# A change to a kernel

A Trainium2 kernel in raw Bass. Each change is traced through the code before it is run; then its result is given, and at the end why.

## The inputs

From the reference program:

~~~python
D_MODEL = 1024
BATCH = 1
SEQ = 512
DEPTH = 1
CTX_LEN = 256
GRID_W = 64
GDN_HEADS = 4
GDN_HEAD_DIM = 128
GDN_WIDTH = GDN_HEADS * GDN_HEAD_DIM
CONV_W = 5
CHUNK = 64
ROPE_BASE = 10000.0
NA_HEADS = 8
NA_HEAD_DIM = 64
NA_WIDTH = NA_HEADS * NA_HEAD_DIM
NA_ROWS = 8
NA_COLS = 16
MIX_WIDTH = GDN_WIDTH + NA_WIDTH
IN_COLS = 4 * GDN_WIDTH + 4 * GDN_HEADS + 3 * NA_WIDTH
N_EXPERTS = 16
CAPACITY_FACTOR = 2
D_EXPERT = 1024
EPS = 1e-6
DEPTH_2 = 2
N_META = 16
D_MIX = D_MODEL
D_POOL = D_MIX // 4
D_CONV = D_MIX // 4
D_RET = D_MIX - D_POOL - D_CONV
POOL_WINDOWS = (2, 4, 8, 16)
N_POOL_GROUPS = len(POOL_WINDOWS)
POOL_GROUP = D_POOL // N_POOL_GROUPS
CONV_WIDTH = 31
RET_HEADS = 4
RET_HEAD_DIM = D_RET // RET_HEADS
D_FF = ((8 * D_MODEL // 3 + 63) // 64) * 64
D_IN = D_POOL + 2 * D_CONV + 4 * D_RET
DEEPNORM_ALPHA = (2.0 * DEPTH_2) ** 0.25
DEEPNORM_BETA = (8.0 * DEPTH_2) ** -0.25
LN_EPS = 1e-5
_drawn_inputs = setup_inputs
def setup_inputs(seed=0):
    out = dict(first_inputs(seed))
    for name, value in second_inputs(seed + 1).items():
        if name != "x":
            out[name + "_2"] = value
    return out
def setup_inputs(seed=0):
    import zlib
    import numpy as np
    out = dict(_drawn_inputs(seed))
    spreads = {}
    factors = {'b_mod': 3.33,
     'norm_ffn': 2.715,
     'a_log': 3.447,
     'gdn_norm': 3.768,
     'na_rpb': 8.0,
     'pool_scale_2': 5.206,
     'conv_db_2': 8.0,
     'conv_ln_g_2': 6.159,
     'conv_ln_b_2': 8.0,
     'ret_gn_g_2': 5.336}
    for name, (base, spread) in spreads.items():
        noise = np.random.default_rng([zlib.crc32(name.encode()), seed]).standard_normal(out[name].shape)
        drawn = base * np.exp(spread * noise) if base else spread * noise
        out[name] = __import__('jax').numpy.asarray(drawn.astype(out[name].dtype))
    for name, factor in factors.items():
        out[name] = (out[name] * factor).astype(out[name].dtype)
    return out
~~~

## The kernel

This version passes the check below. Parts that the changes do not touch are left out, as marked.

~~~python
import numpy as np
import concourse.bass as bass
from concourse import mybir
from contextlib import ExitStack
F32 = mybir.dt.float32
F32R = mybir.dt.float32r
U32 = mybir.dt.uint32
ALU = mybir.AluOpType
ACT = mybir.ActivationFunctionType
AX = mybir.AxisListType
P = 128
D = 1024
DK = D // P
T, TC = 512, 256
TT, TCT, NT = T // P, TC // P, (T + TC) // P
HG, DH = 4, 128
# ... lines 17 to 27 left out
SLOT = 4096
RING = 6
RING1 = 3
NE, CAP = 16, 64
NL, NMETA = 2, 16
L = T + NMETA
LH = L // 2
# ... lines 35 to 41 left out
HALF = SLOT // 2
CW = 31
RH, RD = 4, 128
# ... lines 45 to 103 left out
        for half in range(2):
# ... lines 105 to 109 left out
        for half in range(2):
# ... lines 111 to 114 left out
    out, at = {}, 0
# ... lines 116 to 121 left out
        self.arena, self.at, self.end, self.base = arena, start, end, base
    def take(self, *shape):
        n = int(np.prod(shape))
        assert self.at + n <= self.end, (self.at, n, self.end)
        v = self.arena[:, self.at - self.base:self.at - self.base + n]
        self.at += n
        if len(shape) == 2:
            v = v.rearrange("p (a b) -> p a b", a=shape[0])
        elif len(shape) == 3:
            v = v.rearrange("p (a b c) -> p a b c", a=shape[0], b=shape[1])
        return v
# ... lines 133 to 140 left out
        at = sorted(s.num for s in self.held)
# ... lines 142 to 154 left out
def build(nc, A, out):
    with ExitStack() as ctx:
        def sem(name):
            return ctx.enter_context(nc.semaphore(name))
        TOTAL = 53100
        arena_at = -(-nc.sbuf_base // 32) * 32
        arena = nc.alloc_sbuf_tensor_at("arena", [P, TOTAL], F32, offset=arena_at)
        PS = ctx.enter_context(nc.psum_tensor("PS", [P, 8, 512], F32))
# ... lines 163 to 177 left out
def first_block(E):
    nc, A, arena, PS, slots = (E[k] for k in ("nc", "A", "arena", "PS", "slots"))
    sem = PhaseSems(nc)
# ... lines 181 to 184 left out
    B.at = RING * SLOT + HT_AT
    C = {k: tab[:, a:a + n] for k, (a, n) in o1.items()}
# ... lines 187 to 192 left out
    B.at = ht_at + DK * NT * P
# ... lines 194 to 222 left out
    S = Map(arena, RING1 * SLOT, RING * SLOT)
# ... lines 224 to 229 left out
    R = Map(arena, rest_at, E["TOTAL"])
# ... lines 231 to 233 left out
    part = Map(arena, rest_at + 2 * SLOT, E["TOTAL"]).take(2, 512)
# ... lines 235 to 249 left out
    OUTROW = [None, None, GT1, SH2, A2, GT2]
    XORD = [2, 3, 4, 5, 0, 1]
# ... lines 252 to 280 left out
    def squares(act, a, b):
        for t in range(a, b):
            nc.scalar.drain()
            nc.scalar.activation(xsq, xin[:, (t - TCT) % NT, :], ACT.Square, accum_out=ss[:, t:t + 1])
        nc.scalar.drain().then_inc(sq_done, 1)
# ... lines 286 to 294 left out
        nc.vector.tensor_tensor(dg[:, a:b, :], over(C["ident"], b - a), spread(rstd[:, a:b], P), ALU.mult).then_inc(dg_sb, 1)
# ... lines 296 to 409 left out
def attention(E, V):
    nc, A, arena, PS, slots = (E[k] for k in ("nc", "A", "arena", "PS", "slots"))
    sem = V["sem"]
    used, C, yT, sm = E["used"], V["C"], V["yT"], V["sm"]
# ... lines 414 to 416 left out
    R = Map(arena, V["rest_at"], E["TOTAL"])
# ... lines 418 to 421 left out
    S = Map(arena, V["ctx_at"] + SLOT, RING * SLOT)
    BIASN, SCN = 2, 3
    W = TC + KEYS
    bias = S.take(BIASN, 2 * W)
# ... lines 426 to 439 left out
    OUTROW, part, part_late, sel, nffn, shT, a1T = (V[k] for k in ("OUTROW", "part", "part_late", "sel", "nffn", "shT", "a1T"))
    mod_ps, mod_sb, part_sb, m_used, tab_in, nffn_in = (V[k] for k in ("mod_ps", "mod_sb", "part_sb", "m_used", "tab_in", "nffn_in"))
    squares, root, diagonal, turned_half, XORD = (V[k] for k in ("squares", "root", "diagonal", "turned_half", "XORD"))
# ... lines 443 to 464 left out
        return nc.scalar.activation(o, i, ACT.Identity, bias=shT[:, k, x:x + 1], scale=a1T[:, k, x:x + 1])
# ... lines 466 to 481 left out
        u, half = TT + c, int(done is tr_a)
# ... lines 483 to 488 left out
    with nc.Block("na_project") as block:
# ... lines 490 to 506 left out
        def _(pe):
            def mod_row(g):
                first, second = mod_step(g)
# ... lines 510 to 516 left out
            def mod_piece(g):
                first, second = mod_step(g)
# ... lines 519 to 597 left out
        def _(dve):
# ... lines 599 to 611 left out
            for g in range(len(groups)):
# ... lines 613 to 621 left out
                first, second = mod_step(g)
# ... lines 623 to 675 left out
    sem = attend_sem
# ... lines 677 to 692 left out
    with nc.Block("na_attend") as block:
        @block.sync
        def _(sp):
            V["sem"].clear(sp)
# ... lines 697 to 735 left out
                            last = nc.tensor.transpose(turned(e)[:, t * P:(t + 1) * P], sc[:, j % SCN, e * W + t * P:e * W + (t + 1) * P], C["ident"])
# ... lines 737 to 756 left out
        def _(dve):
            for i in range(N + LAG + 2):
                if i < N:
# ... lines 760 to 763 left out
                    for e in range(2):
                        nc.vector.tensor_tensor_reduce(out=sc[:, i % SCN, e * W:(e + 1) * W], in0=scores(i, e), in1=bias[:, i % BIASN, e * W:(e + 1) * W],
                                                       scale=-1.0, scalar=3e38, op0=ALU.add, op1=ALU.min,
                                                       accum_out=nmx[:, 2 * (i % 4) + e:2 * (i % 4) + e + 1]).then_inc(sc_neg, 1)
# ... lines 768 to 825 left out
    V["sem"].release()
# ... lines 827 to 832 left out
def delta_rule(E, V):
    nc, A, arena, PS, slots = (E[k] for k in ("nc", "A", "arena", "PS", "slots"))
    sem = PhaseSems(nc)
    used, C, yT, sm = E["used"], V["C"], V["yT"], V["sm"]
# ... lines 837 to 840 left out
    R = Map(arena, V["rest_at"], E["TOTAL"])
    ktok, qT, kT = R.take(NT, 512), R.take(HG, T), R.take(HG, NT * P)
    sq = R.take(2, 512)
    S = Map(arena, RING1 * SLOT, RING * SLOT)
# ... lines 845 to 863 left out
        sem(x) for x in ("tk_ps", "tk_sb", "sq_sb", "ss_sb", "nrm_ready", "nrm_sqrt", "tok_ready", "pad_zero"))
# ... lines 865 to 946 left out
    (d_ps, ad_ps, kk_ps, lt_ps, a_ps, x_ps, xt_ps, ks_ps, qk_ps, qs_ps, vn_ps, o_ps, ds_ps) = ([sem(f"{x}{d}") for d in range(2)] for x in (
        "d_ps", "ad_ps", "kk_ps", "lt_ps", "a_ps", "x_ps", "xt_ps", "ks_ps", "qk_psd", "qs_ps", "vn_ps", "o_psd", "ds_ps"))
# ... lines 949 to 1031 left out
                nc.tensor.matmul(dst, C["ident"][r, r], C["ident"][r, r], start=True, stop=False)
# ... lines 1033 to 1073 left out
    def query_squares(act, t):
        for h in range(HG):
            last = nc.scalar.activation(abT[:, h * P:(h + 1) * P], qtok[:, t, h * P:(h + 1) * P], ACT.Square,
                                        accum_out=q_squares[:, 4 * t + h:4 * t + h + 1])
# ... lines 1078 to 1133 left out
                        last = nc.tensor.transpose(PS[:, 4 + u % 4, m * P:(m + 1) * P], src, C["ident"])
# ... lines 1135 to 1532 left out
                    last = nc.tensor.transpose(PS[:, FBANK[t], h * P:(h + 1) * P], o_at[t][:, h * P:(h + 1) * P], C["ident"])
# ... lines 1534 to 1648 left out
def experts(E, V):
    nc, A, arena, PS, slots = (E[k] for k in ("nc", "A", "arena", "PS", "slots"))
    sem = PhaseSems(nc)
    used, arrived, C, yT, sm = E["used"], E["arrived"], V["C"], V["yT"], V["sm"]
    GT1, A2, SH2, GT2 = V["GT1"], V["A2"], V["SH2"], V["GT2"]
    chunk_wait = V["chunk_wait"]
    R = Map(arena, V["rest_at"], E["TOTAL"])
    x1, h2 = R.take(TT, D), R.take(TT, D)
    rounded, yT_at = V["rounded"], V["rest_at"] - DK * T
    def plain(name, at, *shape):
        n = int(np.prod(shape))
        return nc.alloc_sbuf_tensor_at(name, [P, n], F32, offset=E["arena_at"] + 4 * at)[:, :].rearrange("p (a n) -> p a n", a=shape[0])
    ht_end = V["ht_at"] + DK * NT * P
    S = Map(arena, -(-(RING * SLOT + sum(offsets(table1())[0]["fold"])) // 8) * 8, ht_end)
    pieces = [S.take(DK // 2, 512) for _ in range(3)] + [yT[:, 4:DK, :]]
    y_hi, y_lo = (rounded(f"out_y_{x}", S.at + (2 * i - 6) * HALF // 2, DK, 2 * P) for i, x in enumerate(("hi", "lo")))
# ... lines 1665 to 1700 left out
        sem(x) for x in ("ht_ps", "ht_sb", "lg_ps", "lg_ready", "aff_e", "aff_done", "aft_ps", "aft_sb", "code_done",
                         "ct_ps", "code_zero"))
    def load_expert_chunk(sp, n, s):
        sp.dma_start(slots[s], A["wts"][bass.ds(W1N + RING * n + s, 1), :, :].rearrange("a p n -> (a p) n")).then_inc(arrived[s], 16)
    with nc.Block("route") as block:
# ... lines 1706 to 1764 left out
                        last = nc.tensor.transpose(PS[:, 4 * half + t, i * P:(i + 1) * P], h2[:, t, k * P:(k + 1) * P], C["ident"])
# ... lines 1766 to 1797 left out
                last = nc.tensor.transpose(PS[0:NE, 5, t * P:(t + 1) * P], aff[:, t, :], C["ident"])
            last.then_inc(aft_ps, 1)
            for _ in range(15):
                nc.tensor.matmul(PS[:, 7, :], C["ident"], h2T[:, 0, :], start=True, stop=True)
            pe.wait_ge(code_done, 1)
            for t in range(TT):
                last = nc.tensor.transpose(PS[:, 6, t * P:(t + 1) * P], code[:, t * P:(t + 1) * P], C["ident"])
            last.then_inc(ct_ps, 1)
        @block.scalar
        def _(act):
            def squares(n):
                act.wait_ge(x1_done, n + 1)
                nc.scalar.activation(sqs, x1[:, YORD[n], :], ACT.Square, accum_out=ss[:, n:n + 1])
                nc.scalar.drain().then_inc(ss_done, 1)
# ... lines 1812 to 1822 left out
            for hf in range(OUTC):
                for x in range(4):
                    nc.scalar.activation(out_part(out_hi[hf], x), out_raw(hf, x), ACT.Copy).then_inc(oh_a, 1)
                nc.scalar.activation(of_tile(y_hi, 1 - hf), of_tile(yT, 1 - hf), ACT.Copy).then_inc(yh_a, 1)
# ... lines 1827 to 1842 left out
        def _(dve):
# ... lines 1844 to 1867 left out
            def tile_low(t):
                dve.wait_ge(yh_a, 2 - t)
                nc.vector.tensor_tensor(of_tile(y_lo, t), of_tile(yT, t), of_tile(y_hi, t).bitcast(F32), ALU.subtract).then_inc(yl_v, 1)
# ... lines 1871 to 1916 left out
    xe_ps, xe_v, xe_a, gu_ps, hs_sb, hid_sb, hd_ps, hd_v, hd_a, ye_ps, ye_sb, cb_ps, cb_sb = (sem(x) for x in (
        "xe_ps", "xe_v", "xe_a", "gu_ps", "hs_sb", "hid_sb", "hd_ps", "hd_v", "hd_a", "ye_ps", "ye_sb", "cb_ps", "cb_sb"))
    gu_mid, ye_mid, oh_sb = sem("gu_mid"), sem("ye_mid"), sem("oh_sb")
    ow_sb, wt_ps, wc_sb = sem("ow_sb"), sem("wt_ps"), sem("wc_sb")
    yh_sb, yl_sb = sem("yh_sb"), sem("yl_sb")
    NP = NE // 2
    CBANK = (0, 1, 6, 7)
# ... lines 1924 to 1936 stand in the diff
    shift, total, mean, scale, low_term = (S0.take(TT) for _ in range(5))
    S0.at = -(-S0.at // 8) * 8
# ... lines 1939 to 1945 stand in the diff
        body(0)
        with eng.Fori(1, NP - 1) as i:
            body(i)
        body(NP - 1, last=True)
    with nc.Block("experts") as block:
        @block.sync
        def _(sp):
            def gate_up_used(i, s):
                sp.wait_ge(gu_ps if s % 2 else gu_mid, 4 * i + (s // 2 + 1))
            def first_round(i, s):
                if s < 2:
                    sp.wait_ge(gu_ps if s % 2 else gu_mid, 4 * i)
                else:
                    sp.wait_ge(ye_ps if s % 2 else ye_mid, 2 * i - (2 - s // 2))
                load_expert_chunk(sp, 2 * i, s)
            def second_round(i, slots_of):
# ... lines 1962 to 1967 stand in the diff
            for s in (RING - 2, RING - 1):
                gate_up_used(0, s)
                load_expert_chunk(sp, 2, s)
# ... lines 1971 to 1991 stand in the diff
            pool.wait_ge(ye_ps, 2 * NP)
            nc.gpsimd.tensor_copy(res[:, :, 0:NMETA], meta_turned)
        @block.tensor
        def _(pe):
# ... lines 1996 to 2007 left out
            def gate_up(i, j):
                for half in range(2):
                    for k in range(DK):
# ... lines 2011 to 2019 left out
                        if k % 4 == 3:
                            last.then_inc(gu_ps if k > 3 else gu_mid, 1)
# ... lines 2022 to 2034 left out
                    last = nc.tensor.transpose(PS[:, 2, t * P:(t + 1) * P], ow[:, t, :], C["ident"])
# ... lines 2036 to 2041 left out
                        last = nc.tensor.transpose(PS[:, 6 + half, f * P:(f + 1) * P], hid[:, c:c + P], C["ident"])
# ... lines 2043 to 2055 left out
            def turned_meta():
                pe.wait_ge(mt_nz, 1)
                for k in range(DK):
                    last = nc.tensor.transpose(PS[:, 3, k * NMETA:(k + 1) * NMETA], meta[:, k * P:(k + 1) * P], C["ident"][0:NMETA, 0:NMETA])
                last.then_inc(mt_ps, 1)
# ... lines 2061 to 2091 left out
                if last:
                    turned_meta()
                down(i, last)
            gather(0)
# ... lines 2096 to 2105 stand in the diff
            def second_rows(i):
# ... lines 2107 to 2112 stand in the diff
                        act.wait_ge(gu_ps, 4 * i + (2 * j + half + 1))
# ... lines 2114 to 2140 stand in the diff
                nc.scalar.activation(scale[:, 2 * n:2 * n + 2], scale[:, 2 * n:2 * n + 2], ACT.Sqrt).then_inc(sd_sb, 1)
            def first_split(x):
                act.wait_ge(arrived[0], 16 * (base[0] + NE + 1))
                at = slice(x * D, (x + 1) * D)
# ... lines 2145 to 2150 stand in the diff
            squares(1, 1)
            squares(1, 2)
            deviation(0)
            squares(1, 3)
            deviation(1)
        @block.vector
        def _(dve):
# ... lines 2158 to 2177 left out
            def combined(i, cs=range(2 * TT)):
                for c in cs:
                    t, half = divmod(c, 2)
                    dve.wait_ge(cb_ps, 8 * i + (c + 1))
# ... lines 2182 to 2187 stand in the diff
                for j in range(2):
                    (a, b) = OWN[j]
                    for half in range(2):
                        lo, hi = half * 512, (half + 1) * 512
                        dve.wait_ge(hs_sb, 4 * i + (2 * j + half + 1))
# ... lines 2193 to 2201 stand in the diff
                turned_weights(i)
                if last:
                    meta_features()
                for half in range(2):
# ... lines 2206 to 2214 stand in the diff
            def low_rows(i, half):
# ... lines 2216 to 2238 stand in the diff
                nc.vector.scalar_tensor_tensor(total, total, 1.0 / D, shift, ALU.mult, ALU.add)
                nc.vector.drain()
                nc.vector.tensor_tensor(total, total, total, ALU.mult)
            def normed(n):
                two = slice(2 * n, 2 * n + 2)
                dve.wait_ge(wq_sb, TT + 2 * n + 2)
                nc.vector.tensor_tensor(scale[:, two], w_sq[:, 0, two], w_sq[:, 1, two], ALU.add)
                nc.vector.tensor_tensor(low_term[:, two], x_sq[:, 0, two], x_sq[:, 1, two], ALU.add)
# ... lines 2247 to 2254 left out
                for t in (2 * n, 2 * n + 1):
                    nc.vector.tensor_scalar(xw[:, t, :], xw[:, t, :], mean[:, t:t + 1], scale[:, t:t + 1], ALU.subtract, ALU.mult).then_inc(nz_sb, 1)
            def meta_normed():
                dve.wait_ge(meta_in, 16)
                dve.wait_ge(xe_ps, 2 * NP)
                nc.vector.reduce_sum(meta_sum, meta, AX.X)
                nc.vector.drain()
                nc.vector.tensor_scalar(meta_mean, meta_sum, 1.0 / D, None, ALU.mult)
                nc.vector.drain()
                nc.vector.tensor_scalar(meta, meta, meta_mean, None, ALU.subtract)
                nc.vector.drain()
                nc.vector.tensor_tensor_reduce(out=xw[0:NMETA, 0, :], in0=meta, in1=meta, scale=1.0, scalar=0.0, op0=ALU.mult, op1=ALU.add, accum_out=meta_sq)
                nc.vector.drain()
                nc.vector.tensor_scalar(meta_scale, meta_sq, 1.0 / D, LN_EPS, ALU.mult, ALU.add).then_inc(mt_va, 1)
                dve.wait_ge(mt_sd, 1)
                nc.vector.reciprocal(meta_scale, meta_scale)
                nc.vector.drain()
# ... lines 2272 to 2278 stand in the diff
                nc.vector.tensor_tensor(to, to, spread(lnin[:, DK:], NMETA), ALU.add).then_inc(mt_sb, 1)
            nc.vector.drain().then_inc(cb_sb, 4)
            first_rows(0)
            each_pair(dve, pair)
# ... lines 2283 to 2288 left out
CSIZE, PIECES, FIRST_ITEM = [], [], []
# ... lines 2290 to 2292 left out
    at = 0
# ... lines 2294 to 2309 left out
for kind in ("ffn", "mixer", "ffn"):
# ... lines 2311 to 2327 left out
S_MIX = S_FFN
# ... lines 2329 to 2332 left out
PARS, NPAR = offsets({k: np.zeros((1, n)) for k, n in [
    ("ln_g", 24), ("ln_b", 24), ("pool_scale", 2), ("conv_db", 2), ("conv_g", 2), ("conv_b", 2), ("gn", 4), ("dw", 2 * CW),
    ("pool_w", 2 * P), ("pw", 2 * 256)]})
def second_block(E):
    nc, A, PS, arrived = (E[k] for k in ("nc", "A", "PS", "arrived"))
# ... lines 2338 to 2340 left out
    sem = E["sem"]
    o2, n2 = offsets(table2())
    B, tab, res, lnin = E["high_map"], E["tab2"], E["res"], E["lnin"]
    C = {k: tab[:, a:a + n] for k, (a, n) in o2.items()}
# ... lines 2345 to 2349 left out
    B.at = -(-B.at // 8) * 8
    h_at = B.at
    B.take(2, DK, L)
    h_hi, h_lo = f32r("h_hi", h_at, DK, L), f32r("h_lo", h_at + DK * L, DK, L)
    par = B.take(NPAR)
    pr = {k: par[:, a:a + n] for k, (a, n) in PARS.items()}
    B.at = -(-B.at // 8) * 8
# ... lines 2357 to 2365 left out
    QN = L // 4
# ... lines 2367 to 2376 left out
    qT, kT, sg, v = M3.take(RH, L), M3.take(RH, L), M3.take(RH, L), M3.take(5, 512)
# ... lines 2378 to 2382 left out
    y_hi, y_lo = h_hi, h_lo
    def halves(ap):
        return ap.rearrange("p (a n) -> p a n", a=2)
    def bank(b, h=None):
        return PS[:, b:b + 2, 0:LH] if h is None else PS[:, b + h, 0:LH]
    def final(l, w):
        return l == NL - 1 and w == 1
    def toks(ap, fin):
        return ap[:, NMETA:] if fin else halves(ap)
    def sums(b, fin):
        return PS[:, b, :] if fin else bank(b)
    def part(ap, h):
        return ap if h is None else ap[:, h * LH:(h + 1) * LH]
    class Sig:
        def __init__(self, name, per, first=0, held=None):
# ... lines 2398 to 2401 left out
        def __init__(self, name, per, first=0):
# ... lines 2403 to 2409 left out
    NU_LN = len(UNITS)
# ... lines 2411 to 2443 left out
    def quads(b, at, x, first, last, mean="mean_d", js=range(4)):
        for j in js:
            mm = nc.tensor.matmul(PS[32 * j:32 * j + 32, b, at:at + QN], C[mean][:, 0:32], x[:, j * QN:(j + 1) * QN], start=first, stop=last)
        return mm
    def spread_quads(b, q):
        for j in range(4):
            mm = nc.tensor.matmul(PS[:, b + j // 2, j % 2 * QN:(j % 2 + 1) * QN], C["pick"][:, j * P:(j + 1) * P], q, start=True, stop=True)
        return mm
    def spread_half(b, q, h):
        r = slice(64 * h, 64 * h + 64)
        for j in (2 * h, 2 * h + 1):
            mm = nc.tensor.matmul(PS[:, b, j % 2 * QN:(j % 2 + 1) * QN], C["pick"][r, j * P:(j + 1) * P], q[r, :], start=True, stop=True)
# ... lines 2456 to 2493 left out
        for kind, k in LN_WORK.get(at, ()):
# ... lines 2495 to 2621 left out
    def ln_act(act, l, uu, split):
        shift = ln_shift(l, uu)
# ... lines 2624 to 2686 left out
        nc.scalar.activation(ashift, shift, ACT.Copy, scale=ALPHA)
# ... lines 2688 to 2703 left out
    def first_features(dve):
        for k in range(DK):
            nc.vector.tensor_scalar(res[:, k, NMETA:], PS[:, k, :], lnin[:, k:k + 1], lnin[:, DK + k:DK + k + 1], ALU.mult, ALU.add).then_inc(ln_n.sem, 1)
        for k in range(DK):
            ln_h.wait(dve, None, 0, k + 1)
            nc.vector.tensor_tensor(h_lo[:, k, :], res[:, k, :], h_hi[:, k, :].bitcast(F32), ALU.subtract).then_inc(ln_lp.sem, 1)
# ... lines 2710 to 2714 left out
    def first_high(act):
        for k in range(DK):
            ln_n.wait(act, None, 0, k + 1)
            nc.scalar.activation(h_hi[:, k, :], res[:, k, :], ACT.Copy).then_inc(ln_h.sem, 1)
        nc.scalar.drain().then_inc(ln_h.sem, DK)
        nc.scalar.activation(ashift, lnin[:, 0:DK], ACT.Copy, scale=0.0)
    def scale_res(act, l, uu, ks=range(DK)):
        nc.scalar.drain()
        for k in ks:
            nc.scalar.activation(res[:, k, :], res[:, k, :], ACT.Identity, scale=ALPHA, bias=ashift[:, k:k + 1]).then_inc(ah_sb.sem, 1)
# ... lines 2725 to 2728 left out
    def landed(eng, l, c):
        eng.wait_ge(arrived[c % RAW], 16 * (base + c // RAW + 1) if l is None else
                    l * (16 * LAYC // RAW) + 16 * (base + c // RAW + 1))
    def piece(i):
        c, at, n, e, x = PIECES[i % NS]
# ... lines 2734 to 2742 left out
        c, raw, hi, _ = piece(i)
# ... lines 2744 to 2755 left out
        _, raw, hi, lo = piece(i)
# ... lines 2757 to 2765 left out
        _, raw, hi, lo = piece(i)
# ... lines 2767 to 2773 left out
        c, at, _, _, _ = PIECES[FIRST_ITEM[f]]
        return c, [slots[c % RAW][:, at + ITEM * x:at + ITEM * (x + 1)] for x in range(4)]
    def weight_sum_1(dve, l, f):
# ... lines 2777 to 2781 left out
        elif l:
# ... lines 2783 to 2797 left out
        ws_sb.wait(dve, l, 4 * f + 3)
        nc.vector.tensor_tensor(a12, a12, a11, ALU.subtract).then_inc(ws_sb.sem, 1)
    LAST_DOWN = [w * S_FFN2 + S_FFN - DK + m for w in range(2) for m in range(DK)]
# ... lines 2801 to 2806 stand in the diff
            if fin:
                mm = nc.tensor.matmul(PS[:, b, :], w[wi], x[xi][:, NMETA:], **ends)
                continue
            for h in hs:
                mm = nc.tensor.matmul(bank(b, h), w[wi], halves(x[xi])[:, h, :], **ends)
        return mm
    STACKED = ((0, 0), (0, 1))
    def first_three(pe, l, uu, i, fin=False):
        def each(z, wi, h, x, first, last):
            if fin:
                lo, hi = max(h * LH, NMETA), (h + 1) * LH
                return nc.tensor.matmul(PS[:, 2 * z, lo - NMETA:hi - NMETA], wts[z][wi][:, k * P:(k + 1) * P], x[:, lo:hi], start=first, stop=last)
            return nc.tensor.matmul(bank(2 * z, h), wts[z][wi][:, k * P:(k + 1) * P], part(x, h), start=first, stop=last)
# ... lines 2820 to 2845 left out
        hi, ends = [piece(i + z)[2] for z in range(3)], []
# ... lines 2847 to 2903 left out
    def hidden_sums_high(act, l, w, fin):
        for n, x in enumerate(SUM_ORDER):
            ks, ts = in_hidden(x, fin)
# ... lines 2907 to 2913 left out
    def hidden_sums_low(dve, l, w, fin):
        for n, x in enumerate(SUM_ORDER):
            ks, ts = in_hidden(x, fin)
# ... lines 2917 to 2923 left out
    def seven_pe(pe, l, w, g, f0, f, fin):
# ... lines 2925 to 2934 left out
        for i, (b, of) in enumerate(((x, (0, 0)), (z, (4, 0)), (x, 2), (y, 3), (x, 1), (y, 4), (x, (4, 1)))):
# ... lines 2936 to 2939 left out
            wt = [v.rearrange("p (k n) -> p k n", n=P) for v in weights(pe, l, FIRST_ITEM[s] + i)]
            for k in range(4):
                if isinstance(of, tuple):
                    ts = tokens_of(of[1], fin)
                    xs = h_hi[:, of[0] + k, ts], h_lo[:, of[0] + k, ts]
                else:
                    ks, ts = in_hidden(of, fin)
# ... lines 2947 to 2951 left out
    def ffn_pe(pe, l, w):
        i = w * S_FFN2
        fin = final(l, w)
        for g, (f0, nf) in enumerate(GROUPS):
            d0 = w * DN + g * DK
            for f in range(f0, f0 + nf):
# ... lines 2958 to 2964 left out
                for z in range(2 if f < FT - 1 else 1):
                    if (f, z) < (1, 1):
                        continue
                    wt = [x.rearrange("p (k n) -> p k n", k=DK) for x in weights(pe, l, i + z)]
# ... lines 2969 to 2978 left out
            for m, h in units:
                wt = [x.rearrange("p (f n) -> p f n", f=nf, n=P) for x in weights(pe, l, i + m)]
# ... lines 2981 to 3005 left out
        fin = final(l, w)
# ... lines 3007 to 3110 left out
        fin = final(l, w)
# ... lines 3112 to 3232 left out
    NU = len(units)
    u_ps, u_a, u_v = Sig("u_ps", NU), Sig("u_a", count["a"]), Sig("u_v", count["v"])
    def made(eng, l, kind, t):
        u_ps.wait(eng, l, place[kind, t] + 1)
    def taken(eng, l, kind, t):
        e, n = done[place[kind, t]]
        (u_a if e == "a" else u_v).wait(eng, l, n)
# ... lines 3240 to 3243 left out
    gq_sb, gv_ps, ge, gr, gi, gb_ps, gz, gy_sb = (Sig(x, RH) for x in (
        "gq_sb", "gv_ps", "ge", "gr", "gi", "gb_ps", "gz", "gy_sb"))
    vc_sb = Sig("vc_sb", 10)
    wo_ps, wo_sb = Sig("wo_ps", NU_LN), Sig("wo_sb", NU_LN)
    yh_sb, yl_p, yl_v = Sig("yh_sb", DK), Sig("yl_p", DK - 1), Sig("yl_v", 1)
    S_OUT = S_MIX + len(in_pieces)
# ... lines 3250 to 3256 left out
    OUT_BANK = [0, 4] + [0, 2] * 3
# ... lines 3258 to 3272 left out
    def mix_pe(pe, l):
        for w, (kind, t, _) in enumerate(units):
# ... lines 3275 to 3281 left out
            if (kind, t) in where:
                i, j = where[kind, t]
                if j == 0 and kind != "xp":
                    wt = weights(pe, l, S_MIX + i)
# ... lines 3286 to 3302 left out
            elif kind == "cb":
                ci.wait(pe, l, 1)
                last = spread_quads(b, mstat[2])
            elif kind == "pw":
                pw = pr["pw"].rearrange("p (k n) -> p k n", k=2)
                for x in range(2):
                    cs_sb.wait(pe, l, x + 1)
                    for h in range(2):
                        last = nc.tensor.matmul(bank(b, h), pw[:, x, t * P:(t + 1) * P], halves(acc[:, x, :])[:, h, :], start=(x == 0), stop=(x == 1))
            elif kind == "v":
                s = KEY_AT[t % 5]
                for k in range(DK):
                    for n, (wi, xi) in enumerate([(0, 0), (1, 0), (0, 1)]):
                        last = nc.tensor.matmul(PS[:, b, 0:256], (h_hi, h_lo)[xi][:, k, s:s + P],
                                                wt[wi].rearrange("p (k n) -> p k n", k=DK)[:, k, :],
                                                start=(k == 0 and n == 0), stop=(k == DK - 1 and n == 2))
# ... lines 3319 to 3325 stand in the diff
            for g, parts in enumerate(KEYS):
                if h:
                    st_sb.wait(pe, l, 4 * (h - 1) + g + 1)
                else:
                    taken(pe, l, *(("pw", 1), ("pool", 0))[g // 2])
                for i, lo, hi, c in parts:
                    s = KEY_AT[i]
                    last = nc.tensor.matmul(PS[:, g, c:c + hi - lo], kT[:, h, s:s + P], qT[:, h, lo:hi], start=True, stop=True)
                last.then_inc(st_ps.sem, 1)
        def values(h):
# ... lines 3336 to 3342 left out
            for hf in range(2):
                lo, hi = hf * LH, (hf + 1) * LH
                parts = [i for i, s in enumerate(SEEN_AT) if s < hi]
                for i in parts:
                    a = max(SEEN_AT[i], lo)
                    c = KEY_COL[i] + a - SEEN_AT[i]
                    last = nc.tensor.matmul(PS[:, 4 + hf, a - lo:LH], v[:, i, h * P:(h + 1) * P], sT[h % 2][:, c:c + hi - a],
# ... lines 3350 to 3359 left out
        def out_part(m, ks):
            wt = [x.rearrange("p (m k n) -> p m k n", m=2, k=DK)[:, m % 2] for x in weights(pe, l, S_OUT + m // 2)]
            for k in ks:
                if m < 2:
                    if k < DK - 1:
# ... lines 3365 to 3371 stand in the diff
        values(0)
        scores(2)
        taken(pe, l, "pw", 0)
# ... lines 3375 to 3398 left out
                    last.then_inc(wo_ps.sem, 1)
        for m, h in UNITS[2:]:
            wo_sb.wait(pe, l, UNITS.index((m - 2, h)) + 1 if (m - 2, h) in UNITS else m - 1)
# ... lines 3402 to 3409 stand in the diff
        scale_res(act, l, 0)
        nc.scalar.drain()
        xz_sb.wait(act, l, 1)
        for w, (kind, t, e) in enumerate(units):
# ... lines 3414 to 3421 left out
            if (kind, t) == ("g", 0):
                for x in range(2):
                    cv_sb.wait(act, l, x + 1)
                    nc.scalar.activation(halves(acc[:, x, :]), conv_acc(x), ACT.Copy).then_inc(ac_sb.sem, 1)
            if kind == "cm":
                for x in range(2):
                    cc_sb.wait(act, l, x + 1)
                    nc.scalar.activation(csq[:, x, :], acc[:, x, :], ACT.Square).then_inc(cq_sb.sem, 1)
            elif kind == "cq":
                taken(act, l, "cq", 0)
                nc.scalar.activation(mstat[2], mstat[2], ACT.Sqrt).then_inc(cr.sem, 1)
            elif kind == "cb":
                for x in range(2):
                    cn_sb.wait(act, l, x + 1)
                    nc.scalar.activation(acc[:, x, :], acc[:, x, :], ACT.Silu, scale=pr["conv_g"][:, x:x + 1], bias=pr["conv_b"][:, x:x + 1]).then_inc(cs_sb.sem, 1)
            if e != "a":
                continue
            made(act, l, kind, t)
            if kind == "xp":
                nc.scalar.activation(halves(xp[:, t, 16:]), bank(b), ACT.Copy).then_inc(u_a.sem, 1)
# ... lines 3442 to 3448 stand in the diff
                    nc.scalar.activation(v[:, t % 5, at:at + P], PS[:, b, P * x:P * x + P], ACT.Copy,
                                         accum_out=vsum[:, 2 * t + x:2 * t + x + 1])
                nc.scalar.drain().then_inc(u_a.sem, 1)
            elif kind == "pw":
                nc.scalar.activation(halves(u[:, t, 0:L]), bank(b), ACT.Copy).then_inc(u_a.sem, 1)
            else:
                nc.scalar.activation(halves(yp[:, t, :]), bank(b), ACT.Copy, scale=pr["pool_scale"][:, t:t + 1]).then_inc(u_a.sem, 1)
        def head_out(h):
# ... lines 3457 to 3459 left out
            nc.scalar.activation(halves(sq2[h % 2]), PS[:, 4:6, 0:LH], ACT.Square).then_inc(gq_sb.sem, 1)
            nc.scalar.activation(halves(qT[:, h, :]), PS[:, 4:6, 0:LH], ACT.Copy).then_inc(ro_sb.sem, 1)
        def group_root(h):
            ge.wait(act, l, h + 1)
            nc.scalar.activation(mstat[h % 2], mstat[h % 2], ACT.Sqrt).then_inc(gr.sem, 1)
        def mixed_hi(k):
            if k >= 4:
                gy_sb.wait(act, l, k - 3)
            nc.scalar.activation(y_hi[:, k, :], ymix[k], ACT.Copy).then_inc(yh_sb.sem, 1)
# ... lines 3469 to 3485 left out
    def mix_pool(pool, l):
# ... lines 3487 to 3514 left out
        def mixed_lo(k):
            yh_sb.wait(pool, l, k + 1)
            nc.gpsimd.tensor_tensor(y_lo[:, k, :], ymix[k], y_hi[:, k, :].bitcast(F32), ALU.subtract).then_inc(yl_p.sem, 1)
# ... lines 3518 to 3526 left out
    def mix_dve(dve, l):
# ... lines 3528 to 3541 left out
        def gated(t):
            taken(dve, l, "cg", t)
            nc.vector.tensor_tensor(halves(u[:, t, CW - 1:]), halves(acc[:, t, :]), bank(unit_bank("ca", t)), ALU.mult).then_inc(u_v.sem, 1)
# ... lines 3545 to 3573 left out
        for t in range(2):
            nc.vector.tensor_tensor(halves(acc[:, t, :]), halves(acc[:, t, :]), bank(b), ALU.subtract).then_inc(cc_sb.sem, 1)
# ... lines 3576 to 3582 left out
        for t in range(2):
            nc.vector.tensor_tensor(halves(acc[:, t, :]), halves(acc[:, t, :]), bank(b), ALU.mult).then_inc(cn_sb.sem, 1)
        nc.vector.drain().then_inc(u_v.sem, 1)
        def decayed(h, groups):
            span = L + P // 2 - NMETA
# ... lines 3588 to 3590 left out
            for g in groups:
                st_ps.wait(dve, l, 4 * h + g + 1)
                for i, lo, hi, c in KEYS[g]:
                    at, y = KEY_COL[i] + lo - SEEN_AT[i], lo - (SEEN_AT[i] if i else NMETA - P // 2)
# ... lines 3595 to 3600 left out
        def group_inverse(h):
            gr.wait(dve, l, h + 1)
            nc.vector.reciprocal(mstat[h % 2], mstat[h % 2]).then_inc(gi.sem, 1)
        def group_scale(h):
# ... lines 3605 to 3611 stand in the diff
        decayed(2, range(4))
        group_eps(0)
        decayed(3, range(2))
        group_inverse(0)
# ... lines 3616 to 3624 left out
        group_inverse(3)
        group_scale(3)
        yh_sb.wait(dve, l, DK)
        nc.vector.tensor_tensor(y_lo[:, DK - 1, :], ymix[DK - 1], y_hi[:, DK - 1, :].bitcast(F32), ALU.subtract).then_inc(yl_v.sem, 1)
# ... lines 3629 to 3639 stand in the diff
    def turned(t, k, b):
        s = NMETA + t * P
        return nc.tensor.transpose(PS[:, b + t, k % 4 * P:(k % 4 + 1) * P], hT[:, k, s:s + P], C["ident"])
# ... lines 3643 to 3645 left out
    with nc.Block("layers") as block:
        @block.sync
        def _(sp):
            for n in range(RAW, NL * LAYC):
# ... lines 3650 to 3653 left out
                sp.dma_start(slots[n % RAW][:, 0:sz], A["wts"][W1N + WEN + n, :, 0:sz]).then_inc(arrived[n % RAW], 16)
# ... lines 3655 to 3663 left out
        def _(pe):
# ... lines 3665 to 3670 left out
            for k in range(4):
                ln_f.wait(pe, NL - 1, 2, k + 1)
# ... lines 3673 to 3676 left out
            ln_n.wait(pe, NL - 1, 2, DK)
            for k in range(4, DK):
                ln_f.wait(pe, NL - 1, 2, k + 1)
# ... lines 3680 to 3721 left out
def lay_out_rest(f, w):
# ... lines 3723 to 3738 left out
    for l in range(NL):
        at = W1N + WEN + LAYC * l
        for kind, name in enumerate(("ffn1", "ffn2")):
# ... lines 3742 to 3758 left out
        wi = f["w_in_2"][l]
# ... lines 3760 to 3815 left out
        at = toe[:, :, NCOL * t:NCOL * (t + 1), KCOL[t]:KCOL[t] + KEYS // ROWS][:, rel]
# ... lines 3817 to 3839 left out
~~~

## The check

Each version is built for the chip and then run in the instruction-level simulator with its race detector on. The run must end, and the outputs must be finite and agree with the reference within bounds. A version can fail by a data race, a semaphore race, a deadlock, NaN or inf, wrong values, a read of memory that it has not written, or a refusal by the build. The simulator fills memory that was never written with NaN and refuses most reads of bytes that still belong to an earlier tile. The race detector takes semaphore waits and drains, with what follows from them, as order. Queue order serves between TensorE's matmuls and transposes, except in the row-tile case below; on another engine it does not order a compute instruction's write after an earlier compute instruction's read, whatever the distance. It also counts as data races, when nothing orders them, two engines on one PSUM bank and 32-partition quadrant, reads included; two matmuls from different row tiles of one tiling mode into one bank and quadrant; and two Pool instructions in which different Q7 cores both read or both write the same 16 partitions, the cores being counted from each operand's start partition. A wait on an engine's compute instruction covers its earlier compute instructions. Most reads of SBUF or PSUM bytes last written under another tensor's name are refused, padding included.

## Change 1, to the kernel above

~~~diff
--- before.py
+++ after.py
@@ -1924,13 +1924,14 @@
     LO, HI = (0, CAP), (CAP, 2 * CAP)
     GATE, UP = [HI, LO], [LO, HI]
     OWN = [LO, HI]
-    fn_in, meta_in, in_ld = sem("fn_in"), sem("meta_in"), sem("in_ld")
+    fn_in, meta_in, in_ld, id_in = sem("fn_in"), sem("meta_in"), sem("in_ld"), sem("id_in")
+    lw_in = sem("lw_in")
     mt_va, mt_sd, mt_nz, mt_ps, mt_sb = (sem(x) for x in ("mt_va", "mt_sd", "mt_nz", "mt_ps", "mt_sb"))
     xw_sb, ns_sb, xq_sb, wq_sb, va_sb, sd_sb, nz_sb, xt_ps = (sem(x) for x in (
         "xw_sb", "ns_sb", "xq_sb", "wq_sb", "va_sb", "sd_sb", "nz_sb", "xt_ps"))
     tab2, res, lnin = E["tab2"], E["res"], E["lnin"]
     xw = h2
-    fn_row = plain("fn_row", yT_at + 4 * 512, 1, D)[:, 0, :]
+    fn_row = plain("fn_row", S.at - 2 * 512, 1, D)[:, 0, :]
     meta = plain("meta_rows", yT_at + 6 * 512, 1, D)[0:NMETA, 0, :]
     S0 = Map(arena, R.at - 512, R.at)
     w_sum, x_sq, w_sq = S0.take(2, TT), S0.take(2, TT), S0.take(2, TT)
@@ -1939,7 +1940,10 @@
     meta_turned = plain("meta_turned", S0.at, DK, NMETA)
     S0.take(DK * NMETA)
     meta_sum, meta_sq, meta_mean, meta_scale = (S0.take(1)[0:NMETA] for _ in range(4))
-    spare = plain("spare", yT_at + 512, 1, 512)[:, 0, :]
+    spare = [plain(f"spare{x}", yT_at + (1 + 3 * x) * 512, 1, 512)[:, 0, :] for x in range(2)]
+    S0.at = -(-S0.at // 8) * 8
+    ident2 = plain("ident2", S0.at, 1, P)[:, 0, :]
+    S0.take(P)
     E["w_hi"], E["w_lo"] = (rounded(x, RAW * SLOT + 2 * HALF * i, 1, 2 * HALF)[:, 0, :] for i, x in enumerate(("w_hi", "w_lo")))
     E["w_h"] = E["sem"]("w_h")
     def each_pair(eng, body):
@@ -1962,6 +1966,7 @@
                 for s in slots_of:
                     gate_up_used(i, s)
                     load_expert_chunk(sp, 2 * i + 1, s)
+            sp.dma_start(fn_row, A["final_norm"].partition_broadcast(P)).then_inc(fn_in, 16)
             second_round(0, range(RING - 2))
             first_round(1, 0)
             first_round(1, 1)
@@ -1971,21 +1976,21 @@
             first_round(1, 2)
             first_round(1, 3)
             second_round(1, range(RING))
+            sp.dma_start(meta, A["meta"]).then_inc(meta_in, 16)
+            sp.dma_start(ident2, A["tab2"][:, 0:P]).then_inc(id_in, 16)
             with sp.Fori(2, NP) as i:
                 for s in range(RING):
                     first_round(i, s)
                 second_round(i, range(RING))
             sp.wait_ge(xe_ps, 2 * NP)
+            sp.dma_start(lnin, A["ln_in"]).then_inc(lw_in, 16)
             sp.dma_start(tab2[:, P:], A["tab2"][:, P:]).then_inc(in_ld, 16)
-            sp.wait_ge(gu_ps, 4 * NP)
-            sp.dma_start(meta, A["meta"]).then_inc(meta_in, 16)
-            sp.dma_start(lnin, A["ln_in"]).then_inc(in_ld, 16)
-            sp.dma_start(fn_row, A["final_norm"].partition_broadcast(P)).then_inc(fn_in, 16)
+            sp.wait_ge(mt_ps, 1)
+            sp.dma_start(tab2[:, 0:P], A["tab2"][:, 0:P]).then_inc(in_ld, 16)
             for s in range(RAW):
                 sp.dma_start(E["low"][:, s * SLOT:(s + 1) * SLOT], A["wts"][W1N + WEN + s, :, :]).then_inc(arrived[s], 16)
-            sp.wait_ge(xt_ps, TT)
-            sp.dma_start(tab2[:, 0:P], A["tab2"][:, 0:P]).then_inc(in_ld, 16)
-            sp.wait_ge(in_ld, 48)
+            sp.wait_ge(in_ld, 32)
+            sp.wait_ge(lw_in, 16)
         @block.gpsimd
         def _(pool):
             pool.wait_ge(mt_sb, 1)
@@ -2096,10 +2101,11 @@
             each_pair(pe, pair)
             last_combine(1)
             pe.wait_ge(cb_sb, 8 * NP + 4)
+            pe.wait_ge(id_in, 16)
             for t in range(TT):
                 pe.wait_ge(nz_sb, t + 1)
                 for k in range(DK):
-                    last = nc.tensor.transpose(PS[:, k, t * P:(t + 1) * P], xw[:, t, k * P:(k + 1) * P], C["ident"])
+                    last = nc.tensor.transpose(PS[:, k, t * P:(t + 1) * P], xw[:, t, k * P:(k + 1) * P], ident2)
                 last.then_inc(xt_ps, 1)
         @block.scalar
         def _(act):
@@ -2107,6 +2113,9 @@
                 act.wait_ge(xe_ps, 2 * i + 2)
                 nc.scalar.activation(xe[:, 4:8, :].rearrange("p k n -> p (k n)"), PS[:, 1, :], ACT.Copy).then_inc(xe_a, 1)
             def pair(i, last=False):
+                if last:
+                    act.wait_ge(mt_va, 1)
+                    nc.scalar.activation(meta_scale, meta_scale, ACT.Sqrt).then_inc(mt_sd, 1)
                 for j in range(2):
                     (a, b), (c, d) = GATE[j], OWN[j]
                     for half in range(2):
@@ -2114,27 +2123,25 @@
                         nc.scalar.activation(hs[c:d, half * 512:(half + 1) * 512], PS[a:b, 2 + 2 * j + half, :],
                                              ACT.Silu).then_inc(hs_sb, 1)
                 if last:
-                    act.wait_ge(mt_va, 1)
-                    nc.scalar.activation(meta_scale, meta_scale, ACT.Sqrt).then_inc(mt_sd, 1)
+                    nc.scalar.activation(meta_sq, meta_scale, ACT.Sqrt)
                 else:
                     second_rows(i + 1)
                 act.wait_ge(hd_ps, 2 * i + 2)
                 nc.scalar.activation(hidT[:, 4:8, :].rearrange("p k n -> p (k n)"), PS[:, 7, :], ACT.Copy).then_inc(hd_a, 1)
                 for half in range(2):
                     if last and half:
-                        for t in range(TT):
+                        for t in range(TT - 1):
                             squares(0, t)
                     act.wait_ge(ye_sb, 2 * i + (half + 1))
                     lo, hi = half * 512, (half + 1) * 512
                     nc.scalar.activation(ye_hi[:, lo:hi], ye[:, lo:hi], ACT.Copy).then_inc(yh_sb, 1)
             def squares(half, t):
                 lo, hi = half * 512, (half + 1) * 512
-                if half == 0 and t == 0:
-                    act.wait_ge(ns_sb, 1)
+                if half == 0:
+                    act.wait_ge(ns_sb, t + 1)
                 act.wait_ge(xw_sb, 4 * half + t + 1)
-                nc.scalar.activation(spare, x1[:, t, lo:hi], ACT.Square, accum_out=x_sq[:, half, t:t + 1])
-                nc.scalar.drain()
-                nc.scalar.activation(spare, xw[:, t, lo:hi], ACT.Square, bias=shift[:, t:t + 1], accum_out=w_sq[:, half, t:t + 1])
+                nc.scalar.activation(spare[0], x1[:, t, lo:hi], ACT.Square, accum_out=x_sq[:, half, t:t + 1])
+                nc.scalar.activation(spare[1], xw[:, t, lo:hi], ACT.Square, bias=shift[:, t:t + 1], accum_out=w_sq[:, half, t:t + 1])
                 nc.scalar.drain().then_inc(wq_sb, 1)
             def deviation(n):
                 act.wait_ge(va_sb, n + 1)
@@ -2145,6 +2152,7 @@
                 nc.scalar.activation(E["w_hi"][:, at], E["low"][:, at], ACT.Copy).then_inc(E["w_h"], 1)
             second_rows(0)
             each_pair(act, pair)
+            squares(0, TT - 1)
             for x in range(3):
                 first_split(x)
             squares(1, 0)
@@ -2182,6 +2190,8 @@
                     x = x1[:, t, half * 512:(half + 1) * 512]
                     nc.vector.tensor_tensor(x, x, PS[:, CBANK[c % 4], :], ALU.add).then_inc(cb_sb, 1)
             def pair(i, last=False):
+                if last:
+                    meta_normed()
                 own_weights(i)
                 if not last:
                     next_onehot(i)
@@ -2193,9 +2203,7 @@
                         nc.vector.tensor_tensor(hid[a:b, lo:hi], hs[a:b, lo:hi], PS[a:b, 2 + 2 * j + half, :], ALU.mult).then_inc(hid_sb, 1)
                     if j == 0 and (not isinstance(i, int) or i):
                         combined(i - 1)
-                if last:
-                    meta_normed()
-                else:
+                if not last:
                     first_rows(i + 1)
                 dve.wait_ge(hd_ps, 2 * i + 1)
                 nc.vector.tensor_copy(hidT[:, 0:4, :].rearrange("p k n -> p (k n)"), PS[:, 6, :]).then_inc(hd_v, 1)
@@ -2206,9 +2214,15 @@
                     dve.wait_ge(ye_ps, 2 * i + (half + 1))
                     lo, hi = half * 512, (half + 1) * 512
                     nc.vector.scalar_tensor_tensor(ye[:, lo:hi], PS[:, 6 + half, :], slot_aff, GT2[:, lo:hi], ALU.mult, ALU.mult).then_inc(ye_sb, 1)
-                    if last:
-                        low_rows(i, half)
-                        last_combined(half)
+                    if last and half:
+                        last_combined(0, (TT - 1,))
+                        low_rows(i, 1)
+                        last_combined(1, range(TT))
+                        last_sums()
+                    elif last:
+                        low_rows(i, 0)
+                        dve.wait_ge(fn_in, 16)
+                        last_combined(0, range(TT - 1))
                 if not last:
                     for half in range(2):
                         low_rows(i, half)
@@ -2216,23 +2230,22 @@
                 dve.wait_ge(yh_sb, 2 * i + (half + 1))
                 lo, hi = half * 512, (half + 1) * 512
                 nc.vector.tensor_tensor(ye_lo[:, lo:hi], ye[:, lo:hi], ye_hi[:, lo:hi].bitcast(F32), ALU.subtract).then_inc(yl_sb, 1)
-            def last_combined(half):
+            def last_combined(half, ts):
                 lo, hi = half * 512, (half + 1) * 512
                 n = 8 * (NP - 1) + 4 * half
-                if not half:
-                    dve.wait_ge(fn_in, 16)
-                for t in range(TT):
+                for t in ts:
                     dve.wait_ge(cb_ps, n + t + 1)
                     x = x1[:, t, lo:hi]
                     nc.vector.tensor_tensor(x, x, PS[:, 4 * half + t, :], ALU.add).then_inc(cb_sb, 1)
                     dve.wait_ge(cb_sb, n + 4 + t + 1)
                     nc.vector.tensor_tensor_reduce(out=xw[:, t, lo:hi], in0=x, in1=fn_row[:, lo:hi], scale=1.0, scalar=0.0, op0=ALU.mult, op1=ALU.add,
                                                    accum_out=w_sum[:, half, t:t + 1]).then_inc(xw_sb, 1)
-                if not half:
-                    dve.wait_ge(xw_sb, TT)
-                    nc.vector.tensor_scalar(shift, w_sum[:, 0, :], -2.0 / D, None, ALU.mult).then_inc(ns_sb, 1)
-                    return
+                    if not half:
+                        dve.wait_ge(xw_sb, t + 1)
+                        nc.vector.tensor_scalar(shift[:, t:t + 1], w_sum[:, 0, t:t + 1], -2.0 / D, None, ALU.mult).then_inc(ns_sb, 1)
+            def last_sums():
                 dve.wait_ge(xw_sb, 2 * TT)
+                dve.wait_ge(ns_sb, TT)
                 nc.vector.tensor_tensor(total, w_sum[:, 0, :], w_sum[:, 1, :], ALU.add)
                 nc.vector.drain()
                 nc.vector.tensor_scalar(mean, total, 1.0 / D, None, ALU.mult)
@@ -2272,7 +2285,7 @@
                 nc.vector.tensor_scalar(meta, meta, meta_scale, None, ALU.mult).then_inc(mt_nz, 1)
             def meta_features():
                 dve.wait_ge(mt_ps, 1)
-                dve.wait_ge(in_ld, 32)
+                dve.wait_ge(lw_in, 16)
                 to = meta_turned
                 nc.vector.tensor_tensor(to, PS[:, 3, 0:DK * NMETA].rearrange("p (k n) -> p k n", k=DK), spread(lnin[:, 0:DK], NMETA), ALU.mult)
                 nc.vector.drain()
@@ -2801,6 +2814,15 @@
     def weights(pe, l, i):
         low_done(pe, l, i)
         return piece(i)[2:]
+    def last_layer(l):
+        return l == NL - 1
+    def half_tokens(h, fin):
+        return slice(NMETA if fin and h == 0 else h * LH, (h + 1) * LH)
+    def half_product(b, w, x, h, first, last):
+        ts = half_tokens(h, True)
+        for i, (wi, xi) in enumerate(((0, 0), (0, 1), (1, 0))):
+            mm = nc.tensor.matmul(PS[:, b + h, ts.start - h * LH:LH], w[wi], x[xi][:, ts], start=(first and i == 0), stop=(last and i == 2))
+        return mm
     def product(b, w, x, first, last, fin=False, hs=range(2), pairs=((0, 0), (0, 1), (1, 0))):
         for i, (wi, xi) in enumerate(pairs):
             ends = dict(start=(first and i == 0), stop=(last and i == len(pairs) - 1))
@@ -3319,7 +3341,7 @@
             else:
                 for k in range(DK):
                     at = j * D + k * P
-                    last = product(b, [x[:, at:at + P] for x in wt], (h_hi[:, k, :], h_lo[:, k, :]), k == 0, k == DK - 1)
+                    last = product(b, [x[:, at:at + P] for x in wt], (h_hi[:, k, :], h_lo[:, k, :]), k == 0, k == DK - 1, fin=last_layer(l) and kind == "g")
             last.then_inc(u_ps.sem, 1)
         def scores(h):
             kq_sb.wait(pe, l, 2 * h + 2)
@@ -3365,7 +3387,7 @@
                         yl_p.wait(pe, l, k + 1)
                     else:
                         yl_v.wait(pe, l, 1)
-                last = product(OUT_BANK[m], [x[:, k, :] for x in wt], (y_hi[:, k, :], y_lo[:, k, :]), k == 0, k == DK - 1)
+                last = product(OUT_BANK[m], [x[:, k, :] for x in wt], (y_hi[:, k, :], y_lo[:, k, :]), k == 0, k == DK - 1, fin=last_layer(l))
             return last
         scores(0)
         scores(1)
@@ -3402,8 +3424,11 @@
             j, part_of = (S_OUT + 1, m % 2) if m < 4 else (S_OUT + m - 2, 0)
             wt = [x.rearrange("p (m k n) -> p m k n", k=DK, n=P) for x in weights(pe, l, j)]
             for k in range(DK):
-                last = product(OUT_BANK[m], [x[:, part_of, k, :] for x in wt], (y_hi[:, k, :], y_lo[:, k, :]), k == 0, k == DK - 1, False,
-                               range(2) if h is None else (h,))
+                ws, ys = [x[:, part_of, k, :] for x in wt], (y_hi[:, k, :], y_lo[:, k, :])
+                if last_layer(l) and h is not None:
+                    last = half_product(OUT_BANK[m], ws, ys, h, k == 0, k == DK - 1)
+                else:
+                    last = product(OUT_BANK[m], ws, ys, k == 0, k == DK - 1, last_layer(l), range(2) if h is None else (h,))
                 ln_half_pe(pe, l, 1, HOOKS.get((m, h, k), ()))
             last.then_inc(wo_ps.sem, 1)
     def mix_act(act, l):
@@ -3442,7 +3467,7 @@
             elif kind == "cg":
                 nc.scalar.activation(halves(acc[:, t, :]), bank(b), ACT.Sigmoid).then_inc(u_a.sem, 1)
             elif kind == "g":
-                nc.scalar.activation(halves(sg[:, t, :]), bank(b), ACT.Silu).then_inc(u_a.sem, 1)
+                nc.scalar.activation(toks(sg[:, t, :], last_layer(l)), sums(b, last_layer(l)), ACT.Silu).then_inc(u_a.sem, 1)
             elif kind == "v":
                 for x in range(2):
                     at = 256 * (t // 5) + P * x
@@ -3605,7 +3630,8 @@
             gb_ps.wait(dve, l, h + 1)
             nc.vector.tensor_tensor(halves(qT[:, h, :]), halves(qT[:, h, :]), bank(GN_BANK[h]), ALU.mult).then_inc(gz.sem, 1)
             nc.vector.drain()
-            nc.vector.scalar_tensor_tensor(qT[:, h, :], qT[:, h, :], pr["gn"][:, h:h + 1], sg[:, h, :], ALU.mult, ALU.mult).then_inc(gy_sb.sem, 1)
+            x = toks(qT[:, h, :], last_layer(l))
+            nc.vector.scalar_tensor_tensor(x, x, pr["gn"][:, h:h + 1], toks(sg[:, h, :], last_layer(l)), ALU.mult, ALU.mult).then_inc(gy_sb.sem, 1)
         kq_sb.wait(dve, l, 2 * RH)
         decayed(0, range(4))
         decayed(1, range(4))
@@ -3629,11 +3655,14 @@
         def evacuate(m, h=None):
             wo_ps.wait(dve, l, UNITS.index((m, h)) + 1)
             ah_sb.wait(dve, l, DK + m + 1)
+            fin = last_layer(l)
             if h is None:
-                nc.vector.tensor_tensor(halves(res[:, m, :]), halves(res[:, m, :]), bank(OUT_BANK[m]), ALU.add).then_inc(wo_sb.sem, 1)
+                x = toks(res[:, m, :], fin)
+                nc.vector.tensor_tensor(x, x, sums(OUT_BANK[m], fin), ALU.add).then_inc(wo_sb.sem, 1)
             else:
-                x = part(res[:, m, :], h)
-                nc.vector.tensor_tensor(x, x, bank(OUT_BANK[m], h), ALU.add).then_inc(wo_sb.sem, 1)
+                ts = half_tokens(h, fin)
+                x = res[:, m, ts]
+                nc.vector.tensor_tensor(x, x, PS[:, OUT_BANK[m] + h, ts.start - h * LH:LH], ALU.add).then_inc(wo_sb.sem, 1)
         ln_dve(dve, l, 1, evacuate)
     fo_ps, fo_a, fo_v, stored = sem("fo_ps"), sem("fo_a"), sem("fo_v"), sem("stored")
     ot = Map(high, g_at, E["TOTAL"], HIGH).take(TT, D)
~~~

### Trace

1. Inventory, in order.
- Semaphores `id_in` and `lw_in` are added. `fn_row` moves to `S.at - 2 * 512`, `spare` becomes two tensors, and `ident2` is taken from S0.
- SP: `fn_row` loads first, `meta` and `ident2` load after `second_round(1)`, `lnin` loads after the last gather, and `tab2[:, 0:P]` loads after `mt_ps`. The `gu_ps` wait and the `xt_ps` wait go.
- PE: the final transposes use `ident2`.
- ACT: the meta Sqrt comes first in the last pair, a second Sqrt writes `meta_sq`, `squares` loses its inner drain, and `squares(0, 3)` comes after the pair.
- DVE: `meta_normed` heads the last pair, `last_combined` is split, and `shift` is made per column.
- Second block: in the last layer `g`, `gy` and the output product skip the 16 meta tokens (banks b and b+h, `sg`, `qT`, `res`).

2. Space in S0. There are 512 columns. 3*8 + 5*4 = 44, aligned to at most 51; `meta_turned` takes 128 and the four meta columns 4, giving at most 183. Aligned again and with `ident2`'s 128 the total is about 312. It fits. The buffer under `R.at - 512` belongs to takes in omitted lines, so whether it is idle in pair 2 cannot be read here.

3. `fn_row` covers S.at-1024 to S.at. With HALF = 2048, `y_hi` covers S.at-6144 to -4096 and `y_lo` -4096 to -2048, so neither is touched. The users of the third `pieces` entry are in omitted lines. Later takes from S are omitted. DVE waits `fn_in` 16 before its first read under the new name. `spare0` covers yT_at+512 to +1024, `spare1` +2048 to +2560, and `meta` +3072 to +4096: disjoint.

4. Does removing `gu_ps >= 4*NP` free SP to overwrite weights? SP now waits `mt_ps` 1 before loading the RAW slots. PE runs `turned_meta()` just before `down(i, last)`, and the hid transposes that `down` needs come after all gate/up products. A wait on a PE instruction covers earlier ones, so the new wait is at least as late for gate/up. Down weights occupy slots 2 to 5 of the second round. The old code had no wait for them at this load either, and the set of RAW slots is unchanged.

5. Overwriting `tab2[:, 0:P]` after `mt_ps`: does PE still read `C["ident"]`? The printed users are the ow transposes, hid transposes and meta transposes. DVE's order, `turned_weights(i)` then `meta_features()`, matches ow before meta. After `turned_meta` come `down`, the last combines and the final transposes, the last now on `ident2` behind `id_in` 16. `ident2` takes the same 128 columns of `A["tab2"]` that went to `tab2[:, 0:P]`; the split at P fits an identity at the head of both tables. The table contents are omitted.

6. Counts. `in_ld` gets two DMAs, 32, and SP waits 32. `lw_in` gets 16, waited on by SP and by `meta_features`. No wait on a shared count can be met by the wrong DMA: DVE formerly waited `in_ld` 32 and now has its own semaphore.

7. `meta_normed` at the head of pair NP-1 = 7 waits `meta_in` 16 (issued in round 1) and `xe_ps` 16. Could `xe_ps` 16 need DVE's pair 7? In pair 6 DVE's `first_rows(7)` already needs gather 7's first half, and `second_rows(7)` is in ACT's pair 6. It does not. `mt_sd` comes from ACT's first instruction in pair 7, which waits only `mt_va`. ACT leaves pair 6 after `ye_sb` 14, which DVE raised in pair 6. No cycle. The scratch write to `xw[0:NMETA, 0, :]`, which is h2, is after all gathers.

8. The second Sqrt on ACT: `activation(meta_sq, meta_scale)` reads `meta_scale`, while DVE does `reciprocal(meta_scale, meta_scale)` after `mt_sd`. Is the write ordered before this read? ACT's waits before it are `gu_ps` 29 to 32. DVE finishes `meta_normed` before `combined(6)`, which it runs after j = 0 and before j = 1. PE's combine 6 has 8 chunks over 4 banks, so chunk 4 must wait for `cb_sb` raised by DVE in pair 7. If PE places that combine before `gate_up(7, 1)`, as DVE's order mirrors, then `gu_ps` 32 follows the reciprocal. PE's body is omitted, so this is the riskiest read. The value does not matter: `meta_sq` has no later reader, and DVE's read of it was before `mt_va`. `meta_scale` is positive either way.

9. Split combine. `cb_sb` before half 0, t is 4 + 56 + t; after its own add it is 61 + t, matching the wait n + 4 + t + 1 = 56 + 5 + t. For half 1, n = 60 and the wait is 65 + t, after 64 + t + 1 increments. `xw_sb` runs 1, 2, 3, then 4, then 5 to 8. `ns_sb` t+1 follows `shift[:, t]`.
Trip half 0: DVE does `low_rows(7, 0)` and t = 0 to 2.
Trip half 1: `ye_sb` 16, t = 3, then `low_rows(7, 1)` waits `yh_sb` 16. ACT gives that after squares t = 0 to 2 (`ns_sb` 1 to 3) and `ye_sb` 16. No cycle. `last_sums` waits `xw_sb` 8 and `ns_sb` 4 before reading `w_sum` and `shift`.

10. `squares` without the inner drain: the two ACTIVATEs write `spare0` with `x_sq` and `spare1` with `w_sq`, all distinct. The trailing drain separates calls and carries `wq_sb`. The total is 8 as before, and `normed` waits 6 and 8.

11. Second block, l = 1. For `g`, `product(fin=True)` writes all 512 columns of bank b; ACT reads `sums(b, True)` into `sg[:, t, 16:]`. `gy` reads exactly those columns; qT's first 16 remain finite, so `mixed_hi` reads written bytes. For m < 2, bank OUT_BANK[m] holds 512 columns and `evacuate` adds them to `res[:, m, 16:]`. For halves, L = 528 and LH = 264: h = 0 uses columns 16..263 of bank b, h = 1 uses 0..263 of bank b+1. `evacuate` uses the same `ts.start - h * LH`. Each half opens its own bank with start, so no accumulation group is cleared by the other (Trainium skill, PSUM page, zero region is one bank). For h None with m >= 2, `product` with fin ignores `hs` and `evacuate` reads the one bank.

12. Unupdated meta columns of `res` in the last layer stay finite. Normalisation is per token, and the last FFN uses `final(1, 1)` on tokens 16 onward. l is a Python integer, as `final(l, w)` already requires. For l = 0 every helper reduces to the old `halves` and `bank` forms.

13. Weighing: counts, cycles and shapes close. What remains is the read of `meta_scale` in step 8, probably closed by the `cb_sb` to PE to `gu_ps` chain, and the early DMAs into `meta`, `ident2` and `fn_row`, whose former owners are omitted. No printed line makes any of them fail. The forecast is a pass, with a data race as the main alternative.

Verdict before the run: it passes the check (chance of passing: 72 in 100).

### Result

The version passed the check. It also gave the right result on a Trainium2 chip.

## Why change 1 passed

A near version failed with a semaphore race:

~~~text
SemaphoreRace: DVE (I-8877) waits for semaphore $138 in_ld >= 32, which can be met by SP (I-7854) (incremented it to 16), SP (I-7855) (incremented it to 32) and also by SP (I-7855) (incremented it to 32), SP (I-7857) (incremented it to 48): on hardware the wait may pass after either.
~~~

From that version to this one:

~~~diff
--- before.py
+++ after.py
@@ -1926,4 +1926,5 @@
     OWN = [LO, HI]
     fn_in, meta_in, in_ld, id_in = sem("fn_in"), sem("meta_in"), sem("in_ld"), sem("id_in")
+    lw_in = sem("lw_in")
     mt_va, mt_sd, mt_nz, mt_ps, mt_sb = (sem(x) for x in ("mt_va", "mt_sd", "mt_nz", "mt_ps", "mt_sb"))
     xw_sb, ns_sb, xq_sb, wq_sb, va_sb, sd_sb, nz_sb, xt_ps = (sem(x) for x in (
@@ -1983,5 +1984,5 @@
                 second_round(i, range(RING))
             sp.wait_ge(xe_ps, 2 * NP)
-            sp.dma_start(lnin, A["ln_in"]).then_inc(in_ld, 16)
+            sp.dma_start(lnin, A["ln_in"]).then_inc(lw_in, 16)
             sp.dma_start(tab2[:, P:], A["tab2"][:, P:]).then_inc(in_ld, 16)
             sp.wait_ge(mt_ps, 1)
@@ -1989,5 +1990,6 @@
             for s in range(RAW):
                 sp.dma_start(E["low"][:, s * SLOT:(s + 1) * SLOT], A["wts"][W1N + WEN + s, :, :]).then_inc(arrived[s], 16)
-            sp.wait_ge(in_ld, 48)
+            sp.wait_ge(in_ld, 32)
+            sp.wait_ge(lw_in, 16)
         @block.gpsimd
         def _(pool):
@@ -2284,5 +2286,5 @@
             def meta_features():
                 dve.wait_ge(mt_ps, 1)
-                dve.wait_ge(in_ld, 32)
+                dve.wait_ge(lw_in, 16)
                 to = meta_turned
                 nc.vector.tensor_tensor(to, PS[:, 3, 0:DK * NMETA].rearrange("p (k n) -> p k n", k=DK), spread(lnin[:, 0:DK], NMETA), ALU.mult)
~~~

The change moves `tab2[:, 0:P]` forward: its DMA now follows `sp.wait_ge(mt_ps, 1)`, the same count that DVE waits for in `meta_features` before it reads `lnin`. A third increment of a shared `in_ld` could then arrive before that read.

The near version shows this. DVE's `in_ld >= 32` could be met by I-7854 with I-7855, or by I-7855 with I-7857. From the code order these are likely `lnin`, `tab2[:, P:]` and `tab2[:, 0:P]`, so the wait could pass without `lnin`.

In this version `lnin` alone increments `lw_in`, and DVE waits `dve.wait_ge(lw_in, 16)`. `in_ld` keeps two DMAs, and its only printed wait, SP's 32, is their total.

The kernel before the change also put three DMAs on `in_ld`. There `sp.wait_ge(xt_ps, TT)` held back the third, and the final transposes behind `xt_ps` need DVE work that follows `meta_features`.

The rule that decides it comes from the message: a wait must not be satisfiable by different increments. The Trainium skill's DMA page supports it: DMAs in flight that share a semaphore can fill each other's count, and only the full 16 means that one DMA has landed.

The trace in hindsight. The forecast was right. Step 6 decided it: `in_ld` totals 32, `lw_in` totals 16, and DVE has its own semaphore. It did not say why the old shared wait had been safe, namely the `xt_ps` wait.



Steps 2, 3, 4, 5 and 8 rest partly on left-out lines: former owners of the moved buffers, PE's order in the last pair, other users of `C["ident"]`. Step 12 takes `l` as a Python integer. The pass settles for this run the doubt about `meta_scale` in step 8, and those about the early loads of `meta`, `ident2` and `fn_row`. The unprinted ordering behind the early loads remains unnamed.

To carry over. When a change moves a DMA earlier and that DMA shares a semaphore with others, list every wait on it and check that no other subset of the DMAs then in flight can reach the waited count. A wait for one DMA's data below the total needs its own semaphore or a gate that holds back the later DMA.
